# Attention scores over all 128 partitions, with zero-padded keys held in U and in a spare part of the work buffer

A Trainium2 kernel in raw Bass, reviewed for correctness before it was run.

## The reference

~~~python
import jax, jax.numpy as jnp
from jax import lax
import numpy as np
D_MODEL = 1024
BATCH = 1
SEQ = 256
DEPTH = 2
HEAD_DIM = 64
EPS = 1e-6
A_HEADS = 8
A_PATTERNS = ((128, 1), (512, 4), (2048, 16))
B_Q_HEADS = 8
B_KV_HEADS = 2
B_GROUP = B_Q_HEADS // B_KV_HEADS
B_WINDOW = 128
ATTN_BLOCK = 128
ROPE_THETA = 500000.0
ROT_DIM = HEAD_DIM // 4
C_HEADS = 8
C_KEY_DIM = D_MODEL // C_HEADS
C_VAL_DIM = D_MODEL // C_HEADS
C_CHUNK = 64
D_FF = (7 * D_MODEL) // 2
N_EXPERTS = 8
TOP_K = 2
MOE_BLOCK = 128
N_EVEN = (DEPTH + 1) // 2
N_ODD = DEPTH // 2
A_WIDTH = A_HEADS * HEAD_DIM
B_Q_WIDTH = B_Q_HEADS * HEAD_DIM
B_KV_WIDTH = B_KV_HEADS * HEAD_DIM
IN_ATTN = 3 * A_WIDTH + B_Q_WIDTH + 2 * B_KV_WIDTH
MIX_ATTN = A_WIDTH + B_Q_WIDTH
C_K_WIDTH = C_HEADS * C_KEY_DIM
C_V_WIDTH = C_HEADS * C_VAL_DIM
IN_REC = 2 * C_K_WIDTH + 2 * C_V_WIDTH
kernel_name = "hybrid_dilated_swa_hgrn2_moe"
def rms_norm(x, g):
    xf = x.astype(jnp.float32)
    y = xf * lax.rsqrt(jnp.mean(xf * xf, axis=-1, keepdims=True) + EPS)
    return (y * g.astype(jnp.float32)).astype(x.dtype)
def rope(x, cos, sin):
    half = ROT_DIM // 2
    xf = x.astype(jnp.float32)
    x1 = xf[..., :half]
    x2 = xf[..., half:ROT_DIM]
    out = jnp.concatenate([x1 * cos - x2 * sin, x2 * cos + x1 * sin, xf[..., ROT_DIM:]], axis=-1)
    return out.astype(x.dtype)
def banded_attention(q, k, v, n_back, sink=None):
    bsz, grp, rep, L, dh = q.shape
    blk = ATTN_BLOCK
    pad = (-L) % blk
    lp = L + pad
    nb = lp // blk
    q = jnp.pad(q, ((0, 0), (0, 0), (0, 0), (0, pad), (0, 0)))
    k = jnp.pad(k, ((0, 0), (0, 0), (0, pad), (0, 0)))
    v = jnp.pad(v, ((0, 0), (0, 0), (0, pad), (0, 0)))
    qb = q.reshape(bsz, grp, rep, nb, blk, dh)
    kb = k.reshape(bsz, grp, nb, blk, dh)
    vb = v.reshape(bsz, grp, nb, blk, dh)
    kk = jnp.concatenate([jnp.concatenate([jnp.zeros_like(kb[:, :, :1]), kb[:, :, :-1]], axis=2), kb], axis=3)
    vv = jnp.concatenate([jnp.concatenate([jnp.zeros_like(vb[:, :, :1]), vb[:, :, :-1]], axis=2), vb], axis=3)
    s = jnp.einsum('bgrnqd,bgnkd->bgrnqk', qb, kk, preferred_element_type=jnp.float32) * (dh ** -0.5)
    qi = jnp.arange(blk)[:, None]
    kj = jnp.arange(2 * blk)[None, :]
    dist = blk + qi - kj
    band = (dist >= 0) & (dist <= n_back)
    valid = band[None] & ((jnp.arange(nb)[:, None, None] > 0) | (kj >= blk)[None])
    s = jnp.where(valid, s, -jnp.inf)
    m = jnp.max(s, axis=-1, keepdims=True)
    if sink is not None:
        sk = sink.astype(jnp.float32)[None, :, :, None, None, None]
        m = jnp.maximum(m, sk)
    p = jnp.exp(s - m)
    l = jnp.sum(p, axis=-1, keepdims=True)
    if sink is not None:
        l = l + jnp.exp(sk - m)
    o = jnp.einsum('bgrnqk,bgnkd->bgrnqd', p, vv.astype(jnp.float32)) / l
    lse = (m + jnp.log(l))[..., 0]
    o = o.reshape(bsz, grp, rep, lp, dh)[:, :, :, :L].astype(q.dtype)
    lse = lse.reshape(bsz, grp, rep, lp)[:, :, :, :L]
    return o, lse
def dilated_attention(q, k, v):
    bsz, nh, S, dh = q.shape
    outs, lses = [], []
    for window, d in A_PATTERNS:
        L = S // d
        def to_res(t):
            return t.reshape(bsz, nh, L, d, dh).transpose(0, 1, 3, 2, 4).reshape(bsz, nh * d, L, dh)
        o, lse = banded_attention(to_res(q)[:, :, None], to_res(k), to_res(v), window // d)
        outs.append(o[:, :, 0].reshape(bsz, nh, d, L, dh).transpose(0, 1, 3, 2, 4).reshape(bsz, nh, S, dh))
        lses.append(lse[:, :, 0].reshape(bsz, nh, d, L).transpose(0, 1, 3, 2).reshape(bsz, nh, S))
    w = jax.nn.softmax(jnp.stack(lses, axis=0), axis=0)
    out = jnp.sum(w[..., None] * jnp.stack(outs, axis=0).astype(jnp.float32), axis=0)
    return out.astype(q.dtype)
def attn_mixer(h, w_in, sinks, w_out, cos, sin):
    bsz, S, _ = h.shape
    proj = h @ w_in
    splits = [A_WIDTH, 2 * A_WIDTH, 3 * A_WIDTH, 3 * A_WIDTH + B_Q_WIDTH, 3 * A_WIDTH + B_Q_WIDTH + B_KV_WIDTH]
    qa, ka, va, qb, kb, vb = jnp.split(proj, splits, axis=-1)
    heads = lambda t, n: t.reshape(bsz, S, n, HEAD_DIM)
    qa = rope(heads(qa, A_HEADS), cos, sin).transpose(0, 2, 1, 3)
    ka = rope(heads(ka, A_HEADS), cos, sin).transpose(0, 2, 1, 3)
    va = heads(va, A_HEADS).transpose(0, 2, 1, 3)
    oa = dilated_attention(qa, ka, va)
    qb = rope(heads(qb, B_Q_HEADS), cos, sin).reshape(bsz, S, B_KV_HEADS, B_GROUP, HEAD_DIM).transpose(0, 2, 3, 1, 4)
    kb = rope(heads(kb, B_KV_HEADS), cos, sin).transpose(0, 2, 1, 3)
    vb = heads(vb, B_KV_HEADS).transpose(0, 2, 1, 3)
    ob, _ = banded_attention(qb, kb, vb, B_WINDOW - 1, sinks.reshape(B_KV_HEADS, B_GROUP))
    mix = jnp.concatenate([oa.transpose(0, 2, 1, 3).reshape(bsz, S, A_WIDTH),
                           ob.transpose(0, 3, 1, 2, 4).reshape(bsz, S, B_Q_WIDTH)], axis=-1)
    return mix @ w_out
def hgrn2_mixer(h, w_in, lower_bound, norm_g, w_out):
    bsz, S, _ = h.shape
    proj = h @ w_in
    q, f, i, g = jnp.split(proj, [C_K_WIDTH, 2 * C_K_WIDTH, 2 * C_K_WIDTH + C_V_WIDTH], axis=-1)
    q = jax.nn.silu(q.astype(jnp.float32))
    fg = lower_bound + (1.0 - lower_bound) * jax.nn.sigmoid(f.astype(jnp.float32))
    k = 1.0 - fg
    logf = jnp.log(fg)
    nc = S // C_CHUNK
    def chunked(t, dim):
        return t.reshape(bsz, nc, C_CHUNK, C_HEADS, dim).transpose(1, 0, 3, 2, 4)
    qc = chunked(q, C_KEY_DIM)
    kc = chunked(k, C_KEY_DIM)
    vc = chunked(i.astype(jnp.float32), C_VAL_DIM)
    bc = jnp.cumsum(chunked(logf, C_KEY_DIM), axis=3)
    causal = jnp.tril(jnp.ones((C_CHUNK, C_CHUNK), dtype=bool))
    def step(state, xs):
        qt, kt, vt, bt = xs
        diff = bt[:, :, :, None, :] - bt[:, :, None, :, :]
        decay = jnp.exp(jnp.where(causal[:, :, None], diff, -jnp.inf))
        att = jnp.einsum('bhtk,bhsk,bhtsk->bhts', qt, kt, decay)
        o = jnp.einsum('bhts,bhsv->bhtv', att, vt) + jnp.einsum('bhtk,bhkv->bhtv', qt * jnp.exp(bt), state)
        b_last = bt[:, :, -1:, :]
        state = jnp.exp(b_last[:, :, 0, :])[..., None] * state + \
            jnp.einsum('bhsk,bhsv->bhkv', kt * jnp.exp(b_last - bt), vt)
        return state, o
    init = jnp.zeros((bsz, C_HEADS, C_KEY_DIM, C_VAL_DIM), jnp.float32)
    _, o = lax.scan(step, init, (qc, kc, vc, bc))
    o = o.transpose(1, 0, 3, 2, 4).reshape(bsz, S, C_HEADS, C_VAL_DIM)
    o = o * lax.rsqrt(jnp.mean(o * o, axis=-1, keepdims=True) + EPS)
    o = o.reshape(bsz, S, C_V_WIDTH) * norm_g.astype(jnp.float32) * jax.nn.silu(g.astype(jnp.float32))
    return o.astype(h.dtype) @ w_out
def swiglu(h, w_gate, w_up, w_down):
    return (jax.nn.silu(h @ w_gate) * (h @ w_up)) @ w_down
def moe_swiglu(h, w_router, w_gate, w_up, w_down):
    bsz, S, D = h.shape
    N = bsz * S
    t = h.reshape(N, D)
    logits = (t @ w_router).astype(jnp.float32)
    top_v, top_e = lax.top_k(logits, TOP_K)
    gates = jax.nn.softmax(top_v, axis=-1)
    e_flat = top_e.reshape(-1).astype(jnp.int32)
    g_flat = gates.reshape(-1)
    tok_flat = jnp.arange(N * TOP_K, dtype=jnp.int32) // TOP_K
    order = jnp.argsort(e_flat)
    e_sorted = e_flat[order]
    tok_sorted = tok_flat[order]
    g_sorted = g_flat[order]
    sizes = jnp.bincount(e_flat, length=N_EXPERTS).astype(jnp.int32)
    padded = ((sizes + MOE_BLOCK - 1) // MOE_BLOCK) * MOE_BLOCK
    start = jnp.cumsum(sizes) - sizes
    pend = jnp.cumsum(padded)
    pstart = pend - padded
    dest = pstart[e_sorted] + (jnp.arange(N * TOP_K, dtype=jnp.int32) - start[e_sorted])
    P = N * TOP_K + N_EXPERTS * MOE_BLOCK
    nblk = P // MOE_BLOCK
    buf = jnp.zeros((P, D), t.dtype).at[dest].set(t[tok_sorted])
    blk_e = jnp.minimum(jnp.searchsorted(pend, jnp.arange(nblk, dtype=jnp.int32) * MOE_BLOCK, side='right'),
                        N_EXPERTS - 1).astype(jnp.int32)
    def expert_block(args):
        xb, e = args
        return (jax.nn.silu(xb @ w_gate[e]) * (xb @ w_up[e])) @ w_down[e]
    yb = lax.map(expert_block, (buf.reshape(nblk, MOE_BLOCK, D), blk_e))
    y = yb.reshape(P, D)[dest] * g_sorted[:, None].astype(t.dtype)
    out = jax.ops.segment_sum(y, tok_sorted, num_segments=N)
    return out.reshape(bsz, S, D)
def setup_inputs(seed: int = 0) -> dict:
    key = jax.random.key(seed)
    ks = jax.random.split(key, 24)
    nrm = lambda k, shape, fan_in: jax.random.normal(k, shape, jnp.float32) * (fan_in ** -0.5)
    x = jax.random.normal(ks[0], (BATCH, SEQ, D_MODEL), jnp.float32)
    offsets = jax.random.randint(ks[1], (BATCH, 1), 0, 1024, dtype=jnp.int32)
    positions = offsets + jnp.arange(SEQ, dtype=jnp.int32)[None, :]
    g_mix = 1.0 + 0.02 * jax.random.normal(ks[2], (DEPTH, D_MODEL), jnp.float32)
    g_ffn = 1.0 + 0.02 * jax.random.normal(ks[3], (DEPTH, D_MODEL), jnp.float32)
    g_final = 1.0 + 0.02 * jax.random.normal(ks[4], (D_MODEL,), jnp.float32)
    w_in_attn = nrm(ks[5], (N_EVEN, D_MODEL, IN_ATTN), D_MODEL)
    w_out_attn = nrm(ks[6], (N_EVEN, MIX_ATTN, D_MODEL), MIX_ATTN)
    attn_sinks = 0.5 * jax.random.normal(ks[7], (N_EVEN, B_Q_HEADS), jnp.float32)
    w_in_rec = nrm(ks[8], (N_ODD, D_MODEL, IN_REC), D_MODEL)
    rec_lower_bounds = 0.5 * jax.random.normal(ks[9], (DEPTH, C_K_WIDTH), jnp.float32)
    rec_norm_g = 1.0 + 0.02 * jax.random.normal(ks[10], (N_ODD, C_V_WIDTH), jnp.float32)
    w_out_rec = nrm(ks[11], (N_ODD, C_V_WIDTH, D_MODEL), C_V_WIDTH)
    w_gate_dense = nrm(ks[12], (N_EVEN, D_MODEL, D_FF), D_MODEL)
    w_up_dense = nrm(ks[13], (N_EVEN, D_MODEL, D_FF), D_MODEL)
    w_down_dense = nrm(ks[14], (N_EVEN, D_FF, D_MODEL), D_FF)
    w_router = nrm(ks[15], (N_ODD, D_MODEL, N_EXPERTS), D_MODEL)
    w_gate_moe = nrm(ks[16], (N_ODD, N_EXPERTS, D_MODEL, D_FF), D_MODEL)
    w_up_moe = nrm(ks[17], (N_ODD, N_EXPERTS, D_MODEL, D_FF), D_MODEL)
    w_down_moe = nrm(ks[18], (N_ODD, N_EXPERTS, D_FF, D_MODEL), D_FF)
    return {"x": x, "positions": positions, "g_mix": g_mix, "g_ffn": g_ffn, "g_final": g_final,
            "w_in_attn": w_in_attn, "w_out_attn": w_out_attn, "attn_sinks": attn_sinks,
            "w_in_rec": w_in_rec, "rec_lower_bounds": rec_lower_bounds, "rec_norm_g": rec_norm_g,
            "w_out_rec": w_out_rec, "w_gate_dense": w_gate_dense, "w_up_dense": w_up_dense,
            "w_down_dense": w_down_dense, "w_router": w_router, "w_gate_moe": w_gate_moe,
            "w_up_moe": w_up_moe, "w_down_moe": w_down_moe}
def reference(x, positions, g_mix, g_ffn, g_final, w_in_attn, w_out_attn, attn_sinks, w_in_rec,
              rec_lower_bounds, rec_norm_g, w_out_rec, w_gate_dense, w_up_dense, w_down_dense,
              w_router, w_gate_moe, w_up_moe, w_down_moe):
    inv_freq = jnp.power(ROPE_THETA, -jnp.arange(0, ROT_DIM, 2, dtype=jnp.float32) / ROT_DIM)
    ang = positions.astype(jnp.float32)[..., None] * inv_freq
    cos = jnp.cos(ang)[:, :, None, :]
    sin = jnp.sin(ang)[:, :, None, :]
    lb = jax.nn.softmax(rec_lower_bounds.astype(jnp.float32), axis=0)
    lb_table = jnp.cumsum(lb, axis=0) - lb[0]
    for layer in range(DEPTH):
        j = layer // 2
        h = rms_norm(x, g_mix[layer])
        if layer % 2 == 0:
            x = x + attn_mixer(h, w_in_attn[j], attn_sinks[j], w_out_attn[j], cos, sin)
            x = x + swiglu(rms_norm(x, g_ffn[layer]), w_gate_dense[j], w_up_dense[j], w_down_dense[j])
        else:
            x = x + hgrn2_mixer(h, w_in_rec[j], lb_table[layer], rec_norm_g[j], w_out_rec[j])
            x = x + moe_swiglu(rms_norm(x, g_ffn[layer]), w_router[j], w_gate_moe[j], w_up_moe[j], w_down_moe[j])
    return rms_norm(x, g_final)
_drawn_inputs = setup_inputs
def setup_inputs(seed=0):
    import zlib
    import numpy as np
    out = dict(_drawn_inputs(seed))
    spreads = {}
    factors = {'g_final': 2.871, 'attn_sinks': 6.487, 'rec_norm_g': 2.722}
    for name, (base, spread) in spreads.items():
        noise = np.random.default_rng([zlib.crc32(name.encode()), seed]).standard_normal(out[name].shape)
        drawn = base * np.exp(spread * noise) if base else spread * noise
        out[name] = __import__('jax').numpy.asarray(drawn.astype(out[name].dtype))
    for name, factor in factors.items():
        out[name] = (out[name] * factor).astype(out[name].dtype)
    return out
~~~

## The kernel before

This version passed the check below.

Parts that the change does not touch are left out, as marked.

~~~python
from contextlib import ExitStack
import numpy as np
import concourse.bass as bass
from concourse import mybir
ALU = mybir.AluOpType
ACT = mybir.ActivationFunctionType
AX = mybir.AxisListType
F32 = mybir.dt.float32
F32R = mybir.dt.float32r
I32 = mybir.dt.int32
U32 = mybir.dt.uint32
U8 = mybir.dt.uint8
P = 128
TT = 2
TOK = P * TT
D = 1024
KC = D // P
EPS = 1e-6
HD = 64
AH, BH, KVH = 8, 8, 2
WIN_A, WIN_B = 128, 127
ROT = 16
THETA = 500000.0
CH = 8
FF = 3584
NE = 8
CAP = 128
UNIT = 2048
BLK = 512
RAW = 7
SPL = 3
FB = FF // BLK
FCH = FF // P
FFN_UNITS = 4 * FB + FCH // 2
LEAD = RAW + SPL
AHEAD = 3
LEVELS = 7
BIG = 3.0e38
SCALE = HD ** -0.5
GATE, UP, TR, YB = 0, 2, 4, 6
TB = (4, 5, 2, 3)
OWN = (2, 3, 4, 7)
OB = (5, 6, 4, 7)
SB, PB, VB = (0, 1), 2, (4, 5)
QKT = (0, 1, 2, 3, 6, 7, 3)
OUT_A = ((3, 6), (7, 0))
FILLER = {0: (6, 0, 0, 4), 1: (6, 1, 0, 4), 2: (7, 0, 0, 4), 3: (7, 1, 0, 4), 4: (8, 0, 0, 4), 5: (8, 1, 0, 4),
          8: (9, 0, 0, 2), 9: (9, 1, 0, 2), 11: (9, 0, 2, 4), 12: (9, 1, 2, 4),
          13: (10, 0, 0, 2), 14: (10, 0, 2, 4), 16: (10, 1, 0, 2), 17: (10, 1, 2, 4)}
SPLIT_AT = {2: 10, 4: 11, 8: 12, 16: 13}
LAST = ((TR, TR + 1), (GATE, UP))
OUT_R = ((0, 1), (6, 7))
# ... lines 53 to 77 left out
def build(nc, x, positions, g_mix, g_ffn, g_final, w_in_attn, w_out_attn, attn_sinks, w_in_rec,
# ... lines 79 to 81 left out
    with ctx:
        def sb(name, shape, dt=F32):
            return ctx.enter_context(nc.sbuf_tensor(name, shape, dt))
        def sem(name):
            return ctx.enter_context(nc.semaphore(name))
# ... lines 87 to 89 left out
        X = sb("X", [P, TT, D])
        U = sb("U", [P, TT, D])
# ... lines 92 to 115 left out
        ST = sb("ST", [P, TOK], F32R)
        mk = sb("mk", [P, 3, NE])
        att = sb("att", [P, 3, 16])
        rt = sb("rt", [P, 12, TT, 8])
        rti = sb("rti", [P, TT, 8], U32)
        cols = sb("cols", [P, TT, 2 * NE + 1])
        gates = sb("gates", [P, TT, 2 * NE])
        gl = sb("gl", [P, TT])
        ebase = sb("ebase", [P, 8])
        rowf = sb("rowf", [P, 4, TT, 8])
        row_f = sb("row_f", [P, 4, TT, 2])
        row_to = sb("row_to", [P, TT, 2], U32)
        row_from = sb("row_from", [P, TT, 2], U32)
        cnt = sb("cnt", [P, 4])
        nrounds = sb("nrounds", [P, 2], I32)
        bank = [ctx.enter_context(nc.psum_tensor(f"bank{i}", [P, BLK], F32)) for i in range(8)]
        def w_at(a, n):
            return work[:, a:a + n]
        NH = 2 * AH + BH + 2 * KVH + AH
        proj = w_at(0, TT * NH * HD).rearrange("p (t h d) -> p t h d", t=TT, h=NH)
        qkT = w_at(4608, 13 * TOK).rearrange("p (c n) -> p c n", c=13)
        sc = w_at(7936, 3 * 384).rearrange("p (s n) -> p s n", s=3)
        pT = w_at(9088, 2 * 384).rearrange("p (s n) -> p s n", s=2)
        rp = w_at(9856, 4 * TT * 26 * 8).rearrange("p (s t h d) -> p s t h d", s=4, t=TT, h=26)
        mi = w_at(4608, 3 * 384).bitcast(I32).rearrange("p (s n) -> p s n", s=3)
        mf = w_at(4608 + 1152, 5 * 384).rearrange("p (s n) -> p s n", s=5)
        biasA = w_at(11520, 384)
        biasB = w_at(11904, 384)
        rows = work[0:56, 12288:12288 + P]
        qT = w_at(0, 2048)
        kT = w_at(2048, 2048)
        fT = w_at(4096, 2048)
        aT = w_at(8192, 2048)
        aX = w_at(10240, 1024)
        V = w_at(11264, 2048).rearrange("p (t n) -> p t n", t=TT)
        sq = w_at(0, 2048).rearrange("p (s n) -> p s n", s=4)
        tot = [fT] + [w_at(6144 + 2048 - (4096 >> i), 2048 >> i) for i in range(1, LEVELS)]
        xr, xr2 = w_at(12416, P), w_at(12544, P)
        H = w_at(0, TT * FF).rearrange("p (t f) -> p t f", t=TT)
        xrow = w_at(3584, D)
        ybuf = w_at(4608, D)
        y_hi = [t_hi[:, 4 * m:4 * m + 4, CAP:2 * CAP] for m in range(2)]
        y_lo = [t_lo[:, 4 * m:4 * m + 4, CAP:2 * CAP] for m in range(2)]
        S = w_at(8704, TOK).rearrange("p (t c) -> p t c", t=TT)
        SL = w_at(8960, TOK).rearrange("p (t c) -> p t c", t=TT)
# ... lines 161 to 163 left out
        sent = nc.dram_tensor("sent", [(2 * NE + 1) * CAP, D], F32).ap()
        done = nc.dram_tensor("done", [2 * NE * CAP, D], F32).ap()
# ... lines 166 to 177 left out
        row_in, wr_in, gf_in = sem("row_in"), sem("wr_in"), sem("gf_in")
        sinks = sem("sinks")
        loaded = [sem(f"loaded{i}") for i in range(RAW)]
        hi_done, lo_done = sem("hi_done"), sem("lo_done")
        hi_half, lo_half = sem("hi_half"), sem("lo_half")
        unit_done = sem("unit_done")
        full = [sem(f"full{i}") for i in range(8)]
        free = [sem(f"free{i}") for i in range(8)]
        pool_seq, act_seq, dve_seq = sem("pool_seq"), sem("act_seq"), sem("dve_seq")
        consts = sem("consts")
        sq_done = sem("sq_done")
        rs_done = sem("rs_done")
        u_done = sem("u_done")
        sg_done = sem("sg_done")
        row_done = sem("row_done")
        th_done = sem("th_done")
        x_half, x_part = sem("x_half"), sem("x_part")
        rope_r, rope_s = sem("rope_r"), sem("rope_s")
        rope_m = sem("rope_m")
        lb_e = sem("lb_e")
        lb_d = sem("lb_d")
        roped = sem("roped")
        mx_ready, ex_ready = sem("mx_ready"), sem("ex_ready")
        p_ready, pv_done, oh_done = sem("p_ready"), sem("pv_done"), sem("oh_done")
        fg_done = sem("fg_done")
        qk_done = sem("qk_done")
        tot_done = sem("tot_done")
        qp_done, near_done = sem("qp_done"), sem("near_done")
        lev_done = sem("lev_done")
        kr_done = sem("kr_done")
        osq_done, oss_done, ostd_done = sem("osq_done"), sem("oss_done"), sem("ostd_done")
        hh_done = sem("hh_done")
        wr_hi_d, wr_split = sem("wr_hi_d"), sem("wr_split")
        rt_d, rt_e = sem("rt_d"), sem("rt_e")
        mask_done, rounds_in = sem("mask_done"), sem("rounds_in")
        mk_zero, gate_set = sem("mk_zero"), sem("gate_set")
        s_done = sem("s_done")
        last_done = sem("last_done")
        y_half, yh_done, part_sq, bias_set = sem("y_half"), sem("yh_done"), sem("part_sq"), sem("bias_set")
        zero_set, zeroed, shares_set = sem("zero_set"), sem("zeroed"), sem("shares_set")
        rows_set, rows_sent, row_block = sem("rows_set"), sem("rows_sent"), sem("row_block")
        y_stored, y_back = sem("y_stored"), sem("y_back")
        out_done, stored = sem("out_done"), sem("stored")
# ... lines 221 to 242 left out
        FILLS = {GATE: 4, GATE + 1: 3 + 1, UP: 4, UP + 1: 3 + 1, TR: 4, TR + 1: 3, YB: 1, YB + 1: 1}
        FULLS = {GATE + 1: 1, UP + 1: 1, TR: 4, TR + 1: 3}
        ROUND = dict([(f"fill{b}", c) for b, c in FILLS.items()] + [(f"full{b}", c) for b, c in FULLS.items()],
# ... lines 246 to 248 left out
        Y_FREED = (13, 14)
        ZEROED = 2 * NE - 1 + NE + 1
# ... lines 251 to 302 left out
        def _(pool):
            pool.memset(ident[:], 0.0).then_inc(pool_seq, 1)
            pool.memset(tri[:], 1.0).then_inc(pool_seq, 1)
            pool.memset(ones[:], 1.0).then_inc(consts, 1)
            pool.memset(epsc[:, 0:1], EPS).then_inc(consts, 1)
            pool.memset(epsc[:, 1:2], float(np.pi / 2)).then_inc(consts, 1)
            pool.wait_ge(pool_seq, 2)
            pool.affine_select(out=ident[:], in_=ident[:], compare_op=ALU.not_equal, fill=1.0, base=0,
                               pattern=[[-1, P]], channel_multiplier=1).then_inc(consts, 1)
            pool.affine_select(out=tri[:], in_=tri[:], compare_op=ALU.is_gt, fill=0.0, base=0,
                               pattern=[[1, P]], channel_multiplier=-1).then_inc(consts, 1)
            pool.iota(slots[:], pattern=[[1, P]], base=1, channel_multiplier=0,
                      allow_small_or_imprecise_dtypes=True).then_inc(consts, 1)
            pool.iota(iota8[:], pattern=[[1, 8]], base=0, channel_multiplier=0,
                      allow_small_or_imprecise_dtypes=True).then_inc(consts, 1)
            pool.iota(mi[:, 0, 0:P], pattern=[[-1, P]], base=0, channel_multiplier=1).then_inc(consts, 1)
            pool.iota(mi[:, 0, P:3 * P], pattern=[[-1, TOK]], base=P, channel_multiplier=1).then_inc(consts, 1)
            pool.iota(mi[:, 1, 0:P], pattern=[[0, P]], base=0, channel_multiplier=1).then_inc(consts, 1)
            pool.iota(mi[:, 1, P:2 * P], pattern=[[1, P]], base=0, channel_multiplier=0).then_inc(consts, 1)
            pool.iota(mi[:, 1, 2 * P:3 * P], pattern=[[1, P]], base=0, channel_multiplier=-1).then_inc(consts, 1)
            pool.memset(mk[:, 0, :], 0.0).then_inc(mk_zero, 1)
            pool.wait_ge(unit_done, 20)
            pool.memset(zeros, 0.0).then_inc(zero_set, 1)
            pool.wait_ge(zero_set, 1)
            for r in range(1, 2 * NE):
                pool.dma_start(sent[r * CAP:(r + 1) * CAP, :], zeros).then_inc(zeroed, 16)
            for r in range(NE - 1, 2 * NE):
                pool.dma_start(done[r * CAP:(r + 1) * CAP, :], zeros).then_inc(zeroed, 16)
            pool.wait_ge(zeroed, 16 * ZEROED)
            pool.dma_start(sent[2 * NE * CAP:, :], zeros).then_inc(y_stored, 16)
            for hf in range(2):
                pool.wait_ge(fg_done, 4 * (hf + 1))
                for lev in range(1, LEVELS):
                    w = 1024 >> (lev - 1)
                    below = tot[lev - 1][:, hf * w:(hf + 1) * w].rearrange("p (n two) -> p n two", two=2)
                    if lev > 1:
                        pool.wait_ge(tot_done, hf * (LEVELS - 1) + lev - 1)
                    pool.tensor_tensor(tot[lev][:, hf * w // 2:(hf + 1) * w // 2], below[:, :, 0],
                                       below[:, :, 1], ALU.mult).then_inc(tot_done, 1)
            for j in range(4):
                pool.wait_ge(qp_done, j + 1)
                pair = [w[:, j * BLK:(j + 1) * BLK].rearrange("p (n two) -> p n two", two=2) for w in (qT, kT)]
                pool.tensor_tensor(aX[:, j * 256:(j + 1) * 256], pair[0][:, :, 1], pair[1][:, :, 0],
# ... lines 346 to 358 left out
            seq = [2]
            def link(ins):
                ins.then_inc(pool_seq, 1)
                seq[0] += 1
                pool.wait_ge(pool_seq, seq[0])
# ... lines 364 to 422 left out
        def _(act):
            n = Tally()
            def link(ins):
                ins.then_inc(act_seq, 1)
                act.wait_ge(act_seq, n.step("seq"))
            def wait_full(b):
                n.step(f"fill{b}")
                act.wait_ge(full[b], n.step(f"full{b}"))
            def wait_units(k, *banks):
                saw_product(*banks)
# ... lines 433 to 445 left out
            def split_to(k):
                while n.count.get("u", 0) < k:
# ... lines 448 to 455 left out
                    for half, signal in ((slice(0, UNIT // 2), hi_half), (slice(UNIT // 2, UNIT), hi_done)):
                        if u == 1:
                            act.wait_ge(head_in if signal is hi_half else loaded[0], 16)
                        act.activation(w_hi[:, (u - 1) % SPL, half], raw[:, r, half], ACT.Copy).then_inc(signal, 1)
            act.dma_start(rows[0:16, :], g_mix.rearrange("l (k p) -> (l k) p", p=P)).then_inc(gain_in, 16)
            act.dma_start(rows[16:32, :], g_ffn.rearrange("l (k p) -> (l k) p", p=P)).then_inc(small_in, 16)
# ... lines 462 to 468 left out
            def rms(k):
                for t in range(TT):
                    link(act.activation(U[:, t, :], X[:, t, :], ACT.Square, accum_out=ss[:, k, t:t + 1]))
                act.activation(ss[:, k, 2:4], ss[:, k, 0:2], ACT.Sqrt, scale=1.0 / D,
                               bias=epsc[:, 0:1]).then_inc(sq_done, 1)
            def t_hi_part(gain, first=None, parts=range(4)):
                for j in parts:
# ... lines 476 to 481 left out
                                       scale=col[:, gain + k:gain + k + 1]).then_inc(th_done, 1)
            saw(6, 7)
            act.wait_ge(consts, 12)
            act.activation(epsc[:, 3:4], epsc[:, 0:1], ACT.Copy)
            act.wait_ge(free[6], 1)
            t_hi_part(0, first=0)
            split_to(SPL)
            act.wait_ge(x_in, 16 * TT)
            rms(0)
            act.wait_ge(lb_d, 1)
            act.activation(lbc[:, 1:3, :], lbc[:, 1:3, :], ACT.Exp).then_inc(lb_e, 1)
            act.wait_ge(rope_r, 1)
            act.activation(rope[:, 5, :, :], rope[:, 3, :, :], ACT.Sin).then_inc(rope_s, 1)
            act.activation(rope[:, 6, :, :], rope[:, 4, :, :], ACT.Sin, scale=-1.0,
                           bias=epsc[:, 1:2]).then_inc(rope_s, 1)
            act.wait_ge(wr_in, 16)
            act.activation(wr_hi, wr[:], ACT.Copy).then_inc(wr_hi_d, 1)
            def place(nb, b):
                to, src = proj_place(nb, 0, bank[b])
                act.activation(to, src, ACT.Copy, scale=ss[:, 0, 4:5]).then_inc(free[b], 1)
            def qk_copy(j):
                c = min(2, 13 - 2 * j)
                act.activation(qkT[:, 2 * j:2 * j + c, :],
                               bank[QKT[j]][:, 0:c * TOK].rearrange("p (c n) -> p c n", c=c),
                               ACT.Copy).then_inc(free[QKT[j]], 1)
            for nb in range(2):
                split_to(nb + 2 + SPL)
                saw_product(2 * nb + 1)
                wait_units(2 * nb + 2, 2 * nb)
                if nb == 0:
                    act.wait_ge(rs_done, 1)
                place(nb, 2 * nb)
            split_to(4 + SPL)
            for j in range(4):
                wait_full(QKT[j])
                if j % 2 == 0:
                    qk_copy(j)
            split_to(6 + SPL)
            saw_product(5)
            wait_units(6, 4)
            place(2, 4)
            for s in range(AH + BH + 3):
                if s == 6:
                    wait_units(9, 3)
                    for t in range(TT):
                        to, src = proj_place(4, t, bank[3][:, t * 256:(t + 1) * 256])
                        ins = act.activation(to, src, ACT.Copy, scale=ss[:, 0, 4 + t:5 + t])
                    ins.then_inc(free[3], 1)
                    wait_full(QKT[4])
                    qk_copy(4)
                    wait_full(QKT[5])
                if s - 3 >= 0 and (s - 3) % 2 == 1:
                    j = (s - 3) // 2
                    saw_product(VB[j % 2])
                    act.wait_ge(pv_done, 2 * j + 2)
                    act.activation(outputs_at(t_hi, h_hi, j), bank[VB[j % 2]][:, 0:TOK], ACT.Copy).then_inc(oh_done, 1)
                if 0 <= s - 2 < AH + BH:
                    h = s - 2
                    wait_full(PB)
                    if h >= 2:
                        act.wait_ge(pv_done, h - 1)
                    act.activation(pT[:, h % 2, :], bank[PB][:, 0:3 * P], ACT.Copy).then_inc(free[PB], 1)
                if s < AH + BH:
                    k, g = s % 3, s >= AH
# ... lines 546 to 558 left out
                if s == AH - 1:
                    wait_full(QKT[6])
                    qk_copy(6)
                if s in SPLIT_AT:
# ... lines 563 to 593 left out
            def hidden_hi(g):
                wait_full(TR + g % 2)
                act.activation(h_hi[:, g % 2, :], bank[TR + g % 2][:], ACT.Copy).then_inc(hh_done, 1)
            ffn_dense(13)
            next_stage(2, 8, 55, (YB, YB + 1, GATE, GATE + 1))
# ... lines 599 to 664 left out
            def expert(last):
                act.activation(epsc[:, 2:3], epsc[:, 0:1], ACT.Silu)
                for b in range(FB):
# ... lines 668 to 672 left out
                    if last and b == 3:
                        wait_full(TR)
                        act.activation(ST[:], bank[TR][:, 0:TOK], ACT.Copy).then_inc(free[TR], 1)
                for g in range(2):
                    hidden_hi(g)
# ... lines 678 to 684 left out
            with act.Fori(0, before) as i:
# ... lines 686 to 688 left out
                wait_units(U0 + FFN_UNITS, YB, YB + 1)
                act.activation(ybuf[:, 0:BLK], bank[YB][:], ACT.Copy).then_inc(free[YB], 1)
                n.count["u"] = U0 + AHEAD
                n.leave(before)
            expert(True)
            act.activation(epsc[:, 2:3], epsc[:, 0:1], ACT.Sqrt)
            act.wait_ge(y_half, 1)
            act.activation(y_hi[0], bank[YB][:].rearrange("p (c n) -> p c n", c=4), ACT.Copy).then_inc(yh_done, 1)
            act.wait_ge(unit_done, unit_at(U0 + FFN_UNITS))
            act.activation(y_hi[1], bank[YB + 1][:].rearrange("p (c n) -> p c n", c=4), ACT.Copy).then_inc(yh_done, 1)
            saw_product(YB, YB + 1)
            def part_square(t, m):
# ... lines 701 to 707 left out
            for t in range(TT):
# ... lines 709 to 711 left out
                act.activation(ss[:, 4, 4 + t:5 + t], ss[:, 4, 2 + t:3 + t], ACT.Sqrt, scale=1.0 / D,
                               bias=ss[:, 4, 6 + t:7 + t]).then_inc(sq_done, 1)
        @block.vector
        def _(dve):
            n = Tally()
            def link(ins):
                ins.then_inc(dve_seq, 1)
                dve.wait_ge(dve_seq, n.step("seq"))
            def wait_full(b):
                n.step(f"fill{b}")
                dve.wait_ge(full[b], n.step(f"full{b}"))
            def wait_units(k, *banks):
                saw_product(*banks)
# ... lines 725 to 747 left out
            def inverse_rms(k):
                dve.wait_ge(sq_done, k + 1)
                dve.reciprocal(ss[:, k, 4:6], ss[:, k, 2:4]).then_inc(rs_done, 1)
                dve.wait_ge(rs_done, k + 1)
            def t_lo_part(gain, first=None, parts=range(4)):
                for j in parts:
# ... lines 754 to 757 left out
                    for c in range(2):
# ... lines 759 to 762 left out
                        if c == 1:
                            ins.then_inc(free[TB[j]], 1)
            dve.wait_ge(consts, 12)
            dist = mi[:, 0, :]
# ... lines 767 to 772 left out
            saw(6, 7)
            dve.wait_ge(full[6], 1)
            dve.tensor_copy(col[:, 0:16], bank[6][:, 0:16]).then_inc(free[6], 1)
            dve.wait_ge(free[6], 1)
            t_lo_part(0, first=0)
            dve.wait_ge(full[7], 1)
            dve.tensor_copy(col[:, 16:56], bank[7][:, 16:56]).then_inc(free[7], 1)
            dve.wait_ge(free[7], 1)
# ... lines 781 to 830 left out
            link(dve.tensor_tensor(lbc[:, 3, :], lbc[:, 1, :], lbc[:, 2, :], ALU.add))
            link(dve.tensor_tensor(lbc[:, 5, :], lbc[:, 3, :], lbc[:, 1, :], ALU.subtract))
            link(dve.tensor_scalar(lbc[:, 6, :], lbc[:, 5, :], -1.0, 1.0, ALU.mult, ALU.add))
            dve.wait_ge(wr_hi_d, 1)
            dve.tensor_tensor(wr_lo, wr[:], wr_hi.bitcast(F32), ALU.subtract).then_inc(wr_split, 1)
            def place(nb, b):
                to, src = proj_place(nb, 1, bank[b])
                dve.tensor_scalar(to, src, ss[:, 0, 5:6], None, ALU.mult).then_inc(free[b], 1)
            def rotate(h0, h1, steps):
                x1, x2 = proj[:, :, h0:h1, 0:8], proj[:, :, h0:h1, 8:16]
                sin = spread(rope[:, 5].rearrange("p t (o d) -> p t o d", o=1), 2, h1 - h0)
                cos = spread(rope[:, 6].rearrange("p t (o d) -> p t o d", o=1), 2, h1 - h0)
                r = [rp[:, i, :, h0:h1, :] for i in range(4)]
                dve.tensor_tensor(r[0], x1, cos, ALU.mult).then_inc(rope_m, 1)
                dve.tensor_tensor(r[1], x2, sin, ALU.mult).then_inc(rope_m, 1)
                dve.tensor_tensor(r[2], x2, cos, ALU.mult).then_inc(rope_m, 1)
                dve.tensor_tensor(r[3], x1, sin, ALU.mult).then_inc(rope_m, 1)
                dve.wait_ge(rope_m, steps + 4)
                dve.tensor_tensor(x1, r[0], r[1], ALU.subtract).then_inc(roped, 1)
                dve.tensor_tensor(x2, r[2], r[3], ALU.add).then_inc(roped, 1)
            def qk_copy(j):
                dve.tensor_copy(qkT[:, 2 * j:2 * j + 2, :],
                                bank[QKT[j]][:].rearrange("p (c n) -> p c n", c=2)).then_inc(free[QKT[j]], 1)
            for nb in range(2):
                split_to(nb + 2 + SPL)
                saw_product(2 * nb)
                wait_units(2 * nb + 2, 2 * nb + 1)
                place(nb, 2 * nb + 1)
                if nb == 0:
                    bias_masks()
            dve.wait_ge(rope_s, 2)
            drained(0, 1, 2, 3)
            rotate(0, 2 * AH, 0)
            split_to(4 + SPL)
            for j in range(4):
                wait_full(QKT[j])
                if j % 2 == 1:
                    qk_copy(j)
            split_to(6 + SPL)
            saw_product(4)
            wait_units(6, 5)
            place(2, 5)
            dve.wait_ge(row_in, 16)
            dve.tensor_scalar(sk8[:], sk8[:], 1.0 / SCALE, None, ALU.mult).then_inc(sinks, 1)
            for s in range(AH + BH + 3):
                if s == 6:
                    wait_full(QKT[4])
                    wait_full(QKT[5])
                    qk_copy(5)
                if s == AH:
                    wait_full(QKT[6])
                if s < AH + BH:
                    k, g = s % 3, s >= AH
                    if s >= 3:
                        dve.wait_ge(full[PB], n.at(f"full{PB}"))
                    wait_full(SB[s % 2])
                    bias, b = biasB if g else biasA, SB[s % 2]
# ... lines 888 to 904 left out
                if 0 <= s - 1 < AH + BH:
                    h = s - 1
                    k, g = h % 3, h >= AH
                    dve.wait_ge(ex_ready, n.step("ex", 3 if g else 2))
                    if g:
                        link(dve.tensor_tensor(att[:, k, 4:6], att[:, k, 4:6], att[:, k, 8:10], ALU.add))
# ... lines 911 to 944 left out
            def hidden_lo(g):
                wait_full(TR + g % 2)
                dve.wait_ge(hh_done, n.step("hh"))
                dve.tensor_tensor(h_lo[:, g % 2, :], bank[TR + g % 2][:], h_hi[:, g % 2, :].bitcast(F32),
                                  ALU.subtract).then_inc(free[TR + g % 2], 1)
# ... lines 950 to 1047 left out
            query(3)
            def own(j):
                wait_full(OWN[j])
                dve.tensor_tensor(aT[:, j * BLK:(j + 1) * BLK].rearrange("p (n c) -> p n c", c=P),
# ... lines 1052 to 1097 left out
            def o_scaled(hf):
                drained(2 * hf, 2 * hf + 1)
                for t in range(TT):
                    f4 = 2 * t + hf
                    for c in range(4):
                        hd = 4 * hf + c
                        uv = U[:, t, hd * P:(hd + 1) * P]
                        ins = dve.scalar_tensor_tensor(uv, bank[OB[f4]][:, c * P:(c + 1) * P],
                                                       ss16[:, 2, t, hd:hd + 1], uv, ALU.mult, ALU.mult)
                    ins.then_inc(free[OB[f4]], 1)
            saw_product(0, 1, 2, 3, 0, 1, 2, 3)
            o_sums(0)
# ... lines 1110 to 1127 left out
            R = [rt[:, i] for i in range(12)]
# ... lines 1129 to 1146 left out
            dve.wait_ge(dve_seq, n.at("seq"))
            dve.wait_ge(mk_zero, 1)
            dve.tensor_tensor(mk[:, 1:3, :], R[6], R[7], ALU.add).then_inc(mask_done, 1)
            inverse_rms(3)
# ... lines 1151 to 1172 left out
            def gather_lo():
                for m, b in enumerate((GATE + 1, UP + 1)):
                    wait_full(b)
                    dve.wait_ge(th_done, n.step("th", 4))
                    for c in range(4):
                        k = 4 * m + c
                        ins = dve.scalar_tensor_tensor(
                            t_lo[:, k, 0:CAP], bank[b][:, c * P:(c + 1) * P], col[:, 24 + k:25 + k],
                            t_hi[:, k, 0:CAP].bitcast(F32), ALU.mult, ALU.subtract)
                    ins.then_inc(free[b], 1)
            def scatter_add(t, banks):
                for m, b in enumerate(banks):
# ... lines 1185 to 1241 left out
            for t in range(TT):
                drained(*LAST[t])
                dve.wait_ge(sq_done, 5 + t)
                link(dve.reciprocal(ss[:, 4, 4 + t:5 + t], ss[:, 4, 4 + t:5 + t]))
                for m in range(2):
# ... lines 1247 to 1250 left out
        def _(pe):
# ... lines 1252 to 1271 left out
            def transposes(rows_of, halves=((), ()), parts=range(4), early=0):
                for j in parts:
# ... lines 1274 to 1278 left out
                    for c in range(2):
                        for t in range(TT):
                            k = 2 * j + c
                            last = pe.transpose(bank[TB[j]][:, c * TOK + t * P:c * TOK + (t + 1) * P],
                                                rows_of[:, t, k * P:(k + 1) * P], ident[:])
                    last.then_inc(full[TB[j]], 1)
            def cols_block(banks, tiles, n_cols=BLK, units=2, fresh=()):
                for b in banks:
# ... lines 1287 to 1312 left out
            open_bank(6)
            pe.transpose(bank[6][:, 0:16], rows[0:16, :], ident[0:16, 0:16]).then_inc(full[6], 1)
            pe.wait_ge(x_in, 16 * TT)
            transposes(X)
            pe.wait_ge(small_in, 48)
            open_bank(7)
            pe.transpose(bank[7][:, 0:56], rows[:], ident[0:56, 0:56]).then_inc(full[7], 1)
            drained(6)
            for j in range(2):
                pe.matmul(bank[6][:], ident[:], X[:, 0, 0:BLK], start=True, stop=True)
            def qk_transposes(j):
                open_bank(QKT[j])
                for c in range(min(2, 13 - 2 * j)):
                    for t in range(TT):
                        hp = 2 * (2 * j + c)
                        last = pe.transpose(bank[QKT[j]][:, c * TOK + t * P:c * TOK + (t + 1) * P],
                                            proj[:, t, hp:hp + 2, :].rearrange("p h d -> p (h d)"), ident[:])
                last.then_inc(full[QKT[j]], 1)
            for nb in range(2):
                cols_block([2 * nb, 2 * nb + 1], TT, fresh=TB if nb == 0 else ())
# ... lines 1333 to 1336 left out
            col_half([4, 5], 0, 1, 2, s)
            pe.wait_ge(roped, 2)
            for j in range(4):
                qk_transposes(j)
# ... lines 1341 to 1348 left out
                    last = col_half([6, 7], t, u - 6, 2, slot[0])
                elif u == 8:
                    if t == 0:
                        open_bank(3)
                    for k in range(KC):
                        if k == KC // 2:
                            unit_rest()
                        ws = slice(k * 256, (k + 1) * 256)
                        last = triple(bank[3][:, t * 256:(t + 1) * 256], t_hi[:, k, t * P:(t + 1) * P],
                                      t_lo[:, k, t * P:(t + 1) * P], w_hi[:, slot[0], ws], w_lo[:, slot[0], ws],
                                      k == 0, k == KC - 1)
                else:
                    if u == 9 and t == 0:
                        drained(VB[1])
                    if k0 == 0:
                        open_bank(OUT_A[u - 9][t])
                    last = col_half(OUT_A[u - 9], t, 0, 2, slot[0], mixed=True, ks=range(k0, k1))
                if t == 1 and k1 == 4:
                    last.then_inc(unit_done, 1)
            def scores(h):
                if h < AH:
                    qc, kc, half = h // 2, 4 + h // 2, h % 2
                else:
                    qc, kc, half = 8 + (h - AH) % 4, 12, (h - AH) // 4
                if h == 0:
                    drained(*QKT[0:4])
                if h == AH:
                    drained(*QKT[4:7])
                pr = slice(half * HD, (half + 1) * HD)
                b = SB[h % 2]
                open_bank(b)
                pe.matmul(bank[b][:, 0:P], qkT[pr, qc, 0:P], qkT[pr, kc, 0:P], start=True, stop=True)
                pe.matmul(bank[b][:, P:3 * P], qkT[pr, qc, P:TOK], qkT[pr, kc, :], start=True,
                          stop=True).then_inc(full[b], 1)
            slot = [0]
            for s in range(AH + BH + 3):
                if s < AH + BH and s != AH:
                    scores(s)
                if 0 <= s - 3 < AH + BH:
                    h = s - 3
                    b = VB[(h // 2) % 2]
                    vh = 28 + h if h < AH else 26 + (h - AH) // 4
                    if h == 0:
                        drained(4, 5)
                    drained(PB)
                    if h % 2 == 0:
                        open_bank(b)
                    o = bank[b][(h % 2) * HD:(h % 2 + 1) * HD, :]
                    pe.matmul(o[:, 0:TOK], proj[:, 0, vh, :], pT[:, h % 2, 0:TOK], start=True, stop=False)
                    pe.matmul(o[:, P:TOK], proj[:, 1, vh, :], pT[:, h % 2, TOK:3 * P], start=False,
                              stop=True).then_inc(pv_done, 1)
                if 0 <= s - 2 < AH + BH:
                    h = s - 2
                    pe.wait_ge(p_ready, 2 * (h + 1))
                    open_bank(PB)
                    for m in range(3):
                        last = pe.transpose(bank[PB][:, m * P:(m + 1) * P], sc[:, h % 3, m * P:(m + 1) * P],
                                            ident[:])
                    last.then_inc(full[PB], 1)
                if s == AH:
                    scores(s)
                if s == AH - 1:
                    pe.wait_ge(roped, 6)
                    qk_transposes(6)
                if s in FILLER:
                    filler(s)
                if s == 5:
                    pe.wait_ge(roped, 4)
                    qk_transposes(4)
                    qk_transposes(5)
# ... lines 1419 to 1430 left out
            def hidden_transposes(g, tiles):
                open_bank(TR + g % 2)
                per = 4 // tiles
                for c in range(per):
                    for t in range(tiles):
                        f0 = (g * per + c) * P
                        last = pe.transpose(bank[TR + g % 2][:, (c * tiles + t) * P:(c * tiles + t + 1) * P],
                                            H[:, t, f0:f0 + P], ident[:])
                last.then_inc(full[TR + g % 2], 1)
            def down_units(g, tiles, ybanks, groups, split_end=False):
                drained(TR + g % 2)
# ... lines 1442 to 1506 left out
            for first in (0, 4):
                for j in range(4):
                    if first == 0 and j == 2:
                        pe.wait_ge(row_done, 2)
                        open_bank(7)
                        pe.matmul(bank[7][:, 0:TOK], ones[:], rs_row[:], start=True, stop=True).then_inc(full[7], 1)
                    if first == j == 0:
                        s = unit()
# ... lines 1515 to 1564 left out
            def own_products(j):
                pe.wait_ge(qk_done, j + 1)
                open_bank(OWN[j])
                pe.matmul(bank[OWN[j]][:], ones[:], aT[:, j * BLK:(j + 1) * BLK], start=True,
                          stop=True).then_inc(full[OWN[j]], 1)
            def level_pair(i):
                for hf in range(2):
                    level(i, hf)
            def outputs(t):
# ... lines 1574 to 1576 left out
                for hf in range(2):
                    b = OB[2 * t + hf]
                    open_bank(b)
                    for c in range(4):
# ... lines 1581 to 1585 left out
                        last = pe.matmul(o, aT[:, hd * TOK + t * P:hd * TOK + (t + 1) * P], V[:, t, vs],
                                         start=t == 0, stop=True)
                    last.then_inc(full[b], 1)
            own_products(0)
            own_products(1)
# ... lines 1591 to 1637 left out
            for k in range(KC):
# ... lines 1639 to 1643 left out
                for t in range(TT):
# ... lines 1645 to 1647 left out
                    if k == KC - 1:
                        last.then_inc(full[t], 1)
            open_bank(4)
            open_bank(5)
            warm_up(8)
            pe.wait_ge(mask_done, 1)
            pe.matmul(bank[4][:, 0:2 * NE], tri[:], mk[:, 1:3, :], start=True, stop=False)
            pe.matmul(bank[4][:, 0:2 * NE], ones[:], mk[:, 0:2, :], start=False, stop=True).then_inc(full[4], 1)
            pe.matmul(bank[5][:, 0:NE], ones[:], mk[:, 1, :], start=True, stop=False)
            pe.matmul(bank[5][:, 0:NE], ones[:], mk[:, 2, :], start=False, stop=True).then_inc(full[5], 1)
            warm_up(4)
            def gather():
                pe.wait_ge(s_done, TT)
                for m, b in enumerate((GATE + 1, UP + 1)):
                    open_bank(b)
                    for c in range(4):
                        k = 4 * m + c
                        for t in range(TT):
                            last = pe.matmul(bank[b][:, c * P:(c + 1) * P], X[:, t, k * P:(k + 1) * P],
                                             S[:, t, :], start=t == 0, stop=t == TT - 1)
                    last.then_inc(full[b], 1)
            def row_transposes():
                pe.wait_ge(row_block, n.step("row", 16))
# ... lines 1671 to 1718 left out
_INS = ["x", "positions", "g_mix", "g_ffn", "g_final", "w_in_attn", "w_out_attn", "attn_sinks", "w_in_rec",
        "rec_lower_bounds", "rec_norm_g", "w_out_rec", "w_gate_dense", "w_up_dense", "w_down_dense",
        "w_router", "w_gate_moe", "w_up_moe", "w_down_moe"]
def kernel(**inputs):
# ... lines 1723 to 1728 left out
    for name in _INS:
        a = _np.ascontiguousarray(inputs[name])
        arrays[f"in_{name}_dram"] = a
        args.append(nc.dram_tensor(f"in_{name}_dram", a.shape, _mybir.dt.from_np(a.dtype), kind="ExternalInput").ap())
    shape = inputs["x"].shape
    out = nc.dram_tensor("out_0_dram", shape, _mybir.dt.float32, kind="ExternalOutput").ap()
# ... lines 1735 to 1738 left out
~~~

## The change

Each attention score matmul contracted over the 64 partitions of one head, taking a half-height slice of both queries and keys. This version contracts over all 128 partitions. The key of each head is stored in its own padded column block (`k_pad`, laid over `U`, and `kv_pad`, in `work`) whose other 64 partitions are zero, so the second head sharing the query chunk adds nothing. GpSimd writes the zeros early, once the first RMS norm has finished with `U`, and the existing PSUM evacuations write the live halves.

~~~diff
--- before.py
+++ after.py
@@ -133,8 +133,10 @@
             return work[:, a:a + n]
         NH = 2 * AH + BH + 2 * KVH + AH
         proj = w_at(0, TT * NH * HD).rearrange("p (t h d) -> p t h d", t=TT, h=NH)
         qkT = w_at(4608, 13 * TOK).rearrange("p (c n) -> p c n", c=13)
+        k_pad = U[:].rearrange("p t d -> p (t d)").rearrange("p (c two n) -> p c two n", c=4, two=2)
+        kv_pad = w_at(12672, 2 * TOK).rearrange("p (two n) -> p two n", two=2)
         sc = w_at(7936, 3 * 384).rearrange("p (s n) -> p s n", s=3)
         pT = w_at(9088, 2 * 384).rearrange("p (s n) -> p s n", s=2)
         rp = w_at(9856, 4 * TT * 26 * 8).rearrange("p (s t h d) -> p s t h d", s=4, t=TT, h=26)
         mi = w_at(4608, 3 * 384).bitcast(I32).rearrange("p (s n) -> p s n", s=3)
@@ -195,9 +197,9 @@
         rope_r, rope_s = sem("rope_r"), sem("rope_s")
         rope_m = sem("rope_m")
         lb_e = sem("lb_e")
         lb_d = sem("lb_d")
-        roped = sem("roped")
+        roped, pad_zero = sem("roped"), sem("pad_zero")
         mx_ready, ex_ready = sem("mx_ready"), sem("ex_ready")
         p_ready, pv_done, oh_done = sem("p_ready"), sem("pv_done"), sem("oh_done")
         fg_done = sem("fg_done")
         qk_done = sem("qk_done")
@@ -320,8 +322,18 @@
             pool.iota(mi[:, 1, 0:P], pattern=[[0, P]], base=0, channel_multiplier=1).then_inc(consts, 1)
             pool.iota(mi[:, 1, P:2 * P], pattern=[[1, P]], base=0, channel_multiplier=0).then_inc(consts, 1)
             pool.iota(mi[:, 1, 2 * P:3 * P], pattern=[[1, P]], base=0, channel_multiplier=-1).then_inc(consts, 1)
             pool.memset(mk[:, 0, :], 0.0).then_inc(mk_zero, 1)
+            pool.wait_ge(sq_done, 1)
+            pool.wait_ge(mk_zero, 1)
+            for hh in range(2):
+                other = slice((1 - hh) * HD, (2 - hh) * HD)
+                if hh:
+                    pool.wait_ge(pad_zero, 2)
+                pool.memset(k_pad[other, :, hh, :], 0.0).then_inc(pad_zero, 1)
+                pool.wait_ge(pad_zero, 2 * hh + 1)
+                pool.memset(kv_pad[other, hh, :], 0.0).then_inc(pad_zero, 1)
+            pool.wait_ge(pad_zero, 4)
             pool.wait_ge(unit_done, 20)
             pool.memset(zeros, 0.0).then_inc(zero_set, 1)
             pool.wait_ge(zero_set, 1)
             for r in range(1, 2 * NE):
@@ -499,8 +511,18 @@
             def place(nb, b):
                 to, src = proj_place(nb, 0, bank[b])
                 act.activation(to, src, ACT.Copy, scale=ss[:, 0, 4:5]).then_inc(free[b], 1)
             def qk_copy(j):
+                if j in (2, 6):
+                    for hh in range(2):
+                        own = slice(hh * HD, (hh + 1) * HD)
+                        if j == 2:
+                            ins = act.activation(k_pad[own, 0:2, hh, :],
+                                                 bank[QKT[j]][own, :].rearrange("p (c n) -> p c n", c=2), ACT.Copy)
+                        else:
+                            ins = act.activation(kv_pad[own, hh, :], bank[QKT[j]][own, 0:TOK], ACT.Copy)
+                    ins.then_inc(free[QKT[j]], 1)
+                    return
                 c = min(2, 13 - 2 * j)
                 act.activation(qkT[:, 2 * j:2 * j + c, :],
                                bank[QKT[j]][:, 0:c * TOK].rearrange("p (c n) -> p c n", c=c),
                                ACT.Copy).then_inc(free[QKT[j]], 1)
@@ -848,8 +870,15 @@
                 dve.wait_ge(rope_m, steps + 4)
                 dve.tensor_tensor(x1, r[0], r[1], ALU.subtract).then_inc(roped, 1)
                 dve.tensor_tensor(x2, r[2], r[3], ALU.add).then_inc(roped, 1)
             def qk_copy(j):
+                if j == 3:
+                    for hh in range(2):
+                        own = slice(hh * HD, (hh + 1) * HD)
+                        ins = dve.tensor_copy(k_pad[own, 2:4, hh, :],
+                                              bank[QKT[j]][own, :].rearrange("p (c n) -> p c n", c=2))
+                    ins.then_inc(free[QKT[j]], 1)
+                    return
                 dve.tensor_copy(qkT[:, 2 * j:2 * j + 2, :],
                                 bank[QKT[j]][:].rearrange("p (c n) -> p c n", c=2)).then_inc(free[QKT[j]], 1)
             for nb in range(2):
                 split_to(nb + 2 + SPL)
@@ -1366,21 +1395,20 @@
                 if t == 1 and k1 == 4:
                     last.then_inc(unit_done, 1)
             def scores(h):
                 if h < AH:
-                    qc, kc, half = h // 2, 4 + h // 2, h % 2
+                    qc, keys_of = h // 2, k_pad[:, h // 2, h % 2, :]
                 else:
-                    qc, kc, half = 8 + (h - AH) % 4, 12, (h - AH) // 4
+                    qc, keys_of = 8 + (h - AH) % 4, kv_pad[:, (h - AH) // 4, :]
                 if h == 0:
+                    pe.wait_ge(pad_zero, 4)
                     drained(*QKT[0:4])
                 if h == AH:
                     drained(*QKT[4:7])
-                pr = slice(half * HD, (half + 1) * HD)
                 b = SB[h % 2]
                 open_bank(b)
-                pe.matmul(bank[b][:, 0:P], qkT[pr, qc, 0:P], qkT[pr, kc, 0:P], start=True, stop=True)
-                pe.matmul(bank[b][:, P:3 * P], qkT[pr, qc, P:TOK], qkT[pr, kc, :], start=True,
-                          stop=True).then_inc(full[b], 1)
+                pe.matmul(bank[b][:, 0:P], qkT[:, qc, 0:P], keys_of[:, 0:P], start=True, stop=True)
+                pe.matmul(bank[b][:, P:3 * P], qkT[:, qc, P:TOK], keys_of, start=True, stop=True).then_inc(full[b], 1)
             slot = [0]
             for s in range(AH + BH + 3):
                 if s < AH + BH and s != AH:
                     scores(s)
~~~

## The check

The check is the build for the chip, then a run in the instruction-level simulator with its race detector on. The run must end, and the outputs must be finite and agree with the reference within bounds. The ways it can end:

A. it passes
B. a data race: two accesses to the same memory (SBUF, PSUM or DRAM) that nothing orders, a PSUM bank conflict among them
C. a semaphore race: a wait that different increments can meet, or an increment or clear that is not ordered with a wait and can change what the wait sees
D. deadlock or hang: instructions wait on each other for ever, whether the build finds the cycle, the simulator stops, or the run times out
E. NaN or inf turns up in an output or on the way
F. wrong values: finite, but they differ from the reference by more than the check allows
G. a read of memory that was never written or still holds another tile's data, or an access out of bounds
H. the build refuses the kernel: no space, an operand or instruction that the hardware rules do not allow, or a check of the builder such as low-precision accumulation
I. the chip stops the program with an error

## The review, before the run

**Layout.** `k_pad` views 2048 columns of `U` as 4 chunks × 2 halves × 256, which fits exactly. The old code read key chunk `4 + h // 2`, half `h % 2`; the new code reads `k_pad[:, h // 2, h % 2, :]`. Evacuation j=2 carries chunks 4 and 5 into `0:2`, and j=3 carries chunks 6 and 7 into `2:4`. Chunk 12 (j=6) goes to `kv_pad[own, hh, :]`, and the old `half = (h - AH) // 4` becomes its index. ACT evacuates j=0, 2, 4, 6 and DVE j=1, 3, 5, so each special case sits on the right engine. No other visible line reads qkT chunks 4–7 or 12.

**Zeros.** For hh=0, `other` is partitions 64–127 and `own` is 0–63; for hh=1 they swap. Every partition of every padded block is written exactly once. The whole query chunk is now read, so both of its halves must be finite. j=0, 1, 4 and 5 still copy all 128 partitions, and the `drained` calls at h==0 and h==AH cover them.

**U reuse.** The first `rms(0)` writes Square results to `U`, each under `link`, then increments `sq_done`.
- Pool zeroes after `pool.wait_ge(sq_done, 1)`.
- ACT writes its halves later in its own order.
- DVE needs `inverse_rms(0)`, which waits on `sq_done`, before it can place anything with `ss[:, 0, 5:6]`.
- The next visible writer of `U` is the following norm, which needs X after the attention output, hence after every score matmul.

**kv_pad space.** It covers work columns 12672–13184. In the attention stage the visible views end at 12416: `biasB` ends at 12288 and `rows` at 12416. `xr` and `xr2` end at 12672. `V` (11264–13312) belongs to the later recurrent stage and shows that the buffer is long enough. `zeros` is written only after `unit_done` 20, beyond attention's 13 units, and Pool has by then also waited for `pad_zero` 4.

**Semaphores.** `pad_zero` gets four increments, all from Pool, each waited for before the next memset: 1, 2, 3, 4. PE waits for 4 at h==0, before any read of either buffer. `sq_done` is incremented only by ACT. Its second increment follows the score matmuls, which follow Pool's wait. Pool needs nothing beyond ACT's first norm, and its constants are finished by then, so there is no cycle.

**Unordered neighbours.** ACT and DVE never wait for `pad_zero`, so their copies may overlap Pool's memsets in time.
- The hh=0 copy and the hh=0 memset use different partitions.
- The hh=0 copy and the hh=1 memset share partitions 0–63 but use interleaved 256-column blocks.
- No byte is shared, so this is safe unless accesses are compared by bounding range.
- The existing kernel already loads `rows[0:16]` and `rows[16:32]` on separate DMAs with separate semaphores, so disjoint partitions are already relied on.

**PSUM.** Each split evacuation increments `free` only on its second instruction. This matches the existing unit 8 copy, where `ins.then_inc(free[3], 1)` follows two activations. Both score matmuls keep `start=True, stop=True` on disjoint columns. The Trainium skill's PSUM page says a starting matmul clears written-bits and not data, so the first block survives.

**Build rules.** Partition starts are 0 or 64, the `k_pad` copy shapes are [64, 2, 256] on both sides, and operands are fp32. N is at most 256. No SBUF is added and only one semaphore is.

**Numerics.** The extra 64 terms are a finite query times zero, so the scores should be unchanged apart from possible summation-order rounding.

**Least trust.** The borrowed space deserves the least trust: a use of `U`, or of work columns 12672–13184, during attention in lines not shown would become a race or corrupt the keys. `U` is overwritten by each norm and the `work` columns by `V`, so a long-lived value there is unlikely.

Chances: A 0.86, B 0.06, C 0.015, D 0.01, E 0.01, F 0.02, G 0.01, H 0.01, I 0.005.

Forecast: A

## The result

The version passed the check. It also gave the right result on a Trainium2 chip.

## An earlier try

An earlier version of this change failed with a data race:

~~~text
RaceCondition: Serialization hazard (Pool instruction with Q7 core 4 writing SBUF partitions 64-79 then Pool instruction with Q7 core 0 writing SBUF partitions 64-79): the earlier instruction is Pool instruction #20 and engine Pool is only synchronized with Pool instructions through #19 when the current instruction issues; two Q7 cores both reading, or both writing, the same 16 SBUF partitions at the same time can corrupt data and hang the Pool engine (seen on trn2 hardware). Make the Pool engine wait for the earlier instruction's completion before it issues the current one.
Earlier instruction:
I-695 :  PL Memset out=[dt.float32@mk_set:[[24, 128], [1, 8]]] mode=Const constant=0  update:S[mk_zero]++1
Current instruction:
I-697 :  PL Memset wait:S[sq_done]>=1 out=[dt.float32@U_set+131072:[[2048, 64], [512, 4], [1, 256]]] mode=Const constant=0  update:S[pad_zero]++1
~~~

From that version to this one:

~~~diff
--- before.py
+++ after.py
@@ -318,22 +318,27 @@
             pool.iota(iota8[:], pattern=[[1, 8]], base=0, channel_multiplier=0,
                       allow_small_or_imprecise_dtypes=True).then_inc(consts, 1)
             pool.iota(mi[:, 0, 0:P], pattern=[[-1, P]], base=0, channel_multiplier=1).then_inc(consts, 1)
             pool.iota(mi[:, 0, P:3 * P], pattern=[[-1, TOK]], base=P, channel_multiplier=1).then_inc(consts, 1)
             pool.iota(mi[:, 1, 0:P], pattern=[[0, P]], base=0, channel_multiplier=1).then_inc(consts, 1)
             pool.iota(mi[:, 1, P:2 * P], pattern=[[1, P]], base=0, channel_multiplier=0).then_inc(consts, 1)
             pool.iota(mi[:, 1, 2 * P:3 * P], pattern=[[1, P]], base=0, channel_multiplier=-1).then_inc(consts, 1)
             pool.memset(mk[:, 0, :], 0.0).then_inc(mk_zero, 1)
             pool.wait_ge(sq_done, 1)
+            pool.wait_ge(mk_zero, 1)
             for hh in range(2):
                 other = slice((1 - hh) * HD, (2 - hh) * HD)
+                if hh:
+                    pool.wait_ge(pad_zero, 2)
                 pool.memset(k_pad[other, :, hh, :], 0.0).then_inc(pad_zero, 1)
+                pool.wait_ge(pad_zero, 2 * hh + 1)
                 pool.memset(kv_pad[other, hh, :], 0.0).then_inc(pad_zero, 1)
+            pool.wait_ge(pad_zero, 4)
             pool.wait_ge(unit_done, 20)
             pool.memset(zeros, 0.0).then_inc(zero_set, 1)
             pool.wait_ge(zero_set, 1)
             for r in range(1, 2 * NE):
                 pool.dma_start(sent[r * CAP:(r + 1) * CAP, :], zeros).then_inc(zeroed, 16)
             for r in range(NE - 1, 2 * NE):
                 pool.dma_start(done[r * CAP:(r + 1) * CAP, :], zeros).then_inc(zeroed, 16)
             pool.wait_ge(zeroed, 16 * ZEROED)
             pool.dma_start(sent[2 * NE * CAP:, :], zeros).then_inc(y_stored, 16)
~~~

## Which parts matter

Each of these was run through the same check:

- the change without its part at lines 324 to 324 (from `pool.wait_ge(unit_done, 20)`) of the kernel before: deadlocked ("DeadlockException: Deadlock detected! / simulate(): machine quiescent with 22 timeline(s) still parked — deadlock: /   core 0 I-1014: parked on DeviceAcquire { device: Engine { engine: Activation, component: WAIT_STAGE }, role: OTHER, parts: DeviceParts { mask: 65535, mode: 0 } }")
- the change without its part at lines 1370 to 1382 (from `qc, kc, half = h // 2, 4 + h // 2, h % 2`) of the kernel before: read memory that it had not written, or went out of bounds ("RuntimeError: Attempt to read data for sbuf tensor work (id: 15) accessed memory that's uninitialized")

## Why

The change passes because, among others, these orders hold: Pool against its own earlier work, PE against the zeros, and every reader against the new place of the keys. One earlier failure and two runs with a part left out bear on these directly.

**Pool against Pool.** The earlier try raced here.
- It went from `pool.memset(mk[:, 0, :], 0.0).then_inc(mk_zero, 1)` past `pool.wait_ge(sq_done, 1)` straight into `k_pad[64:128]`.
- The buffers differ, but the partitions are shared. The tool saw Q7 core 4 writing partitions 64-79 in the 128-partition memset, then core 0 writing 64-79 in the memset that starts at partition 64.
- From the code, `sq_done` reaches Pool through ACT, which first passed `act.wait_ge(consts, 12)`. Those twelve are five from `ones`, two `epsc` columns, `ident` and `tri`, then two from `slots` and `iota8`, then five from `mi`.
- The `mk` memset counts on `mk_zero` instead. It is therefore the one earlier Pool instruction that the wait does not cover, which fits the message "only synchronized with Pool instructions through #19".

`pool.wait_ge(mk_zero, 1)` closes that gap. The waits on `pad_zero` for 1, 2, 3 and 4 give each later memset the completion of the one before it.

All of these waits came in one step. Which of them are needed besides the first was not run. The pairs inside the loop start at the same partition, or touch different partitions. The wait for 4 precedes the memset of `zeros`, whose shape is in lines left out.

**U.** The two Square activations of `rms(0)` each pass through `link`, so both have ended before the Sqrt that carries `.then_inc(sq_done, 1)`. Pool's wait therefore follows the last write of that norm. Without it, Pool could zero `U` while Square was still writing. That was not run.

**PE against the zeros.** In code order, Pool's block stands before `pool.wait_ge(unit_done, 20)`, and PE's `pe.wait_ge(pad_zero, 4)` stands in `scores` before the first score matmul. Four memsets give four increments, so the wait is met exactly. With Pool's block removed, nothing else increments `pad_zero`, so PE waits there for ever. That run deadlocked with 22 timelines parked. The printed line names I-1014, parked on the Activation engine's wait stage, which fits ACT waiting on work that PE never does; which wait it is cannot be read from the text.

**Keys moved.** `qk_copy` no longer writes key chunks 4 to 7 or 12 of `qkT`. With the old `scores` kept, the simulator refused an uninitialised read of `work`. Chunk 12 covers columns 7680 to 7936, past the end of `mf` at 7680 and before `sc` at 7936, so nothing shown writes it before the scores. Which chunk tripped the run is not stated.

**Neighbours in one buffer.** ACT and DVE do not wait for `pad_zero` themselves; their copies into `k_pad` and Pool's memsets only avoid each other's bytes. For one `hh` they take opposite partitions, and for different `hh` they take different 256-column blocks. The detector accepted this. The later copy into `kv_pad` is ordered anyway: PE issues the transposes for j=6 after its wait for `pad_zero` 4, and ACT waits for those transposes. A swapped slice in `other` or `own` would put zeros and keys of `k_pad` on the same bytes with no order shown; not run.

**Numbers.** The extra 64 products in each score are a finite query times zero. The output check passed in the simulator, and the result was right on the chip. No run isolates the zeros themselves, because removing them deadlocks first.

## On a chip

A simulator pass does not show that Pool's eight cores keep apart under every timing on silicon; the tool message calls that overlap "seen on trn2 hardware", and the Trainium skill's page "GPSIMD Engine Reference" says consecutive Pool instructions are not a barrier between cores. The chip result was right, which agrees with the added waits but does not show that each is needed.

## The review in hindsight

The forecast was right. Its sound steps were the partition-and-block argument for copies that do not wait for `pad_zero`, and the count of four increments against PE's wait for 4. The detector accepted the first, and the run without Pool's block bears out the second.

One premise is too loose in "Pool needs nothing beyond ACT's first norm, and its constants are finished by then, so there is no cycle." The deadlock conclusion holds, and the twelve `consts` are finished, but ACT's norm does not cover the `mk` memset. `act.wait_ge(consts, 12)` covers twelve increments, and the `mk` memset increments `mk_zero`. Without `pool.wait_ge(mk_zero, 1)` the kernel races, as the earlier try shows.

The review listed the `pad_zero` waits as counts and did not mention `pool.wait_ge(mk_zero, 1)`. It treated "Unordered neighbours" as an ACT and DVE matter and never asked whether two Pool instructions could meet on the same partitions from different cores. Comparing the start partitions, 0 for `mk` and 64 for `k_pad[other, :, hh, :]`, would have shown why the `mk_zero` wait exists.

## What to carry to other kernels

When a GpSimd instruction starts at a different partition from an earlier one, check that Pool has waited for the earlier one, even if the two write different buffers. Trace what a wait on another engine's semaphore really covers: count the Pool increments that engine waited for, and look for a Pool instruction that signals elsewhere. When data moves to a new buffer, move every reader with it, and match a new wait to increments that still exist.
